# A change to a kernel

A Trainium2 kernel in raw Bass. Each change is traced through the code before it is run; then its result is given, and at the end why.

## The inputs

From the reference program:

~~~python
D_MODEL = 1024
BATCH = 1
SEQ = 128
DEPTH = 1
DEC_BATCH = 1
DEC_SEQ = 512
PAST_LEN = 128
GRID_W = 64
D_CONV = D_MODEL // 2
CONV_GROUPS = 8
CONV_WIDTH = 3
GLA_HEADS = 4
GLA_DV = (D_MODEL - D_CONV) // GLA_HEADS
GLA_DK = GLA_DV // 2
GLA_DK_TOT = GLA_HEADS * GLA_DK
GLA_DV_TOT = GLA_HEADS * GLA_DV
GLA_LOW_RANK = 16
GLA_TAU = 16.0
GLA_CHUNK = 64
N_EXPERTS = 16
EC_CAPACITY_FACTOR = 2
D_EXPERT = 1024
N_MOD = 6
EPS = 1e-6
SPLIT_SIZES = (D_CONV, D_CONV, D_CONV, GLA_DK_TOT, GLA_DK_TOT, GLA_DV_TOT, GLA_DV_TOT, 2 * GLA_LOW_RANK)
P_TOT = 3 * D_CONV + 2 * GLA_DK_TOT + 2 * GLA_DV_TOT + 2 * GLA_LOW_RANK
kernel_name = "hybrid_conv_gla_ec_moe_diffusion_step"
_drawn_inputs = setup_inputs
def setup_inputs(seed: int = 0) -> dict:
    key = jax.random.key(seed)
    ks = jax.random.split(key, 24)
    nrm = lambda k, shape, s: jax.random.normal(k, shape, jnp.float32) * s
    D = D_MODEL
    return {
        "x_prompt": nrm(ks[0], (BATCH, SEQ, D), 1.0),
        "x_sample": nrm(ks[1], (DEC_BATCH, DEC_SEQ, D), 1.0),
        "state_gla_fwd": nrm(ks[2], (DEC_BATCH, DEPTH, GLA_HEADS, GLA_DK, GLA_DV), 0.5),
        "state_gla_bwd": nrm(ks[3], (DEC_BATCH, DEPTH, GLA_HEADS, GLA_DK, GLA_DV), 0.5),
        "c": nrm(ks[4], (DEC_BATCH, D), 1.0),
        "c_ctx": nrm(ks[5], (D,), 1.0),
        "w_mod": nrm(ks[6], (DEPTH, D, N_MOD * D), 0.5 * D ** -0.5),
        "b_mod": nrm(ks[7], (DEPTH, N_MOD * D), 0.02),
        "g_norm1": 1.0 + nrm(ks[8], (DEPTH, D), 0.02),
        "g_norm2": 1.0 + nrm(ks[9], (DEPTH, D), 0.02),
        "w_in": nrm(ks[10], (DEPTH, D, P_TOT), D ** -0.5),
        "w_conv": nrm(ks[11], (DEPTH, CONV_WIDTH, D_CONV), CONV_WIDTH ** -0.5),
        "b_conv": nrm(ks[12], (DEPTH, D_CONV), 0.02),
        "w_a_up_f": nrm(ks[13], (DEPTH, GLA_LOW_RANK, GLA_DK_TOT), GLA_LOW_RANK ** -0.5),
        "b_a_f": 1.0 + nrm(ks[14], (DEPTH, GLA_DK_TOT), 0.5),
        "w_a_up_b": nrm(ks[15], (DEPTH, GLA_LOW_RANK, GLA_DK_TOT), GLA_LOW_RANK ** -0.5),
        "b_a_b": 1.0 + nrm(ks[16], (DEPTH, GLA_DK_TOT), 0.5),
        "g_gla_norm": 1.0 + nrm(ks[17], (DEPTH, GLA_HEADS, GLA_DV), 0.02),
        "w_out": nrm(ks[18], (DEPTH, D, D), D ** -0.5),
        "w_router": nrm(ks[19], (DEPTH, D, N_EXPERTS), D ** -0.5),
        "w_gate": nrm(ks[20], (DEPTH, N_EXPERTS, D, D_EXPERT), D ** -0.5),
        "w_up": nrm(ks[21], (DEPTH, N_EXPERTS, D, D_EXPERT), D ** -0.5),
        "w_down": nrm(ks[22], (DEPTH, N_EXPERTS, D_EXPERT, D), D_EXPERT ** -0.5),
        "g_final": 1.0 + nrm(ks[23], (D,), 0.02),
    }
def setup_inputs(seed=0):
    import zlib
    import numpy as np
    out = dict(_drawn_inputs(seed))
    spreads = {}
    factors = {'state_gla_fwd': 8.0,
     'state_gla_bwd': 8.0,
     'g_norm2': 7.779,
     'b_conv': 8.0,
     'g_gla_norm': 8.0,
     'g_final': 2.898}
    for name, (base, spread) in spreads.items():
        noise = np.random.default_rng([zlib.crc32(name.encode()), seed]).standard_normal(out[name].shape)
        drawn = base * np.exp(spread * noise) if base else spread * noise
        out[name] = __import__('jax').numpy.asarray(drawn.astype(out[name].dtype))
    for name, factor in factors.items():
        out[name] = (out[name] * factor).astype(out[name].dtype)
    return out
~~~

## The kernel

This version passes the check below. Parts that the changes do not touch are left out, as marked.

~~~python
from contextlib import ExitStack
import concourse.bass as bass
from concourse import mybir
F32 = mybir.dt.float32
F32R = mybir.dt.float32r
U32 = mybir.dt.uint32
I32 = mybir.dt.int32
ALU = mybir.AluOpType
ACT = mybir.ActivationFunctionType
AX = mybir.AxisListType
P = 128
D = 1024
KC = D // P
# ... lines 14 to 19 left out
H, DK, DV = 4, 64, 128
# ... lines 21 to 26 left out
SLOTS = CAP_L + CAP_C
# ... lines 28 to 31 left out
R_ALL = 104
# ... lines 33 to 36 left out
SLOT = 4 * D * 4
RING = 229368 // 32 * 32 - RING_SLOTS * SLOT
# ... lines 39 to 41 left out
A_GFIN = A_G2B + 8192
# ... lines 43 to 71 left out
B_ADD = B_GFC + 1024
assert B_ADD + 1024 <= RING and W_XR + 8192 <= RING
PAD = 32
# ... lines 75 to 81 stand in the diff
    jobs += ["xb0", "att0", "att1", "mod8", "xb1", "modT8", "rb", "o0", "att2", "rbT", "o1", "att3", "oT0", "xb2"]
    jobs += ["oT1", "o2", "att4", "xb3", "o3", "oT2", "g1_0", "o4", "oT3", "g1_1", "oT4"]
    jobs += ["wo0", "wo1", "x2T0", "x2T1", "lg0", "wo2", "lg1", "x2T2", "wo3", "lg2", "x2T3", "lg3", "pT", "wo4", "g2_0", "g2_1", "x2T4", "ixT", "lg4", "pTc", "ixTc", "pcT"]
    return jobs
KV_PAIRS = [(0, 7), (1, 6), (2, 5), (3, 4), (8, 9)]
JOBS = first_phase_jobs()
OPENED = ["q0", "q1", "k0"]
LATE = ["wo0", "oT4", "wo1", "x2T0", "wo2", "x2T1", "lg0", "lg1", "wo3", "x2T2", "lg2", "wo4", "x2T3", "lg3", "pT"]
HELD = {"q0": "modT3", "q1": "modT3", "k0": "modT3", "mod5": "la2", "wo4": "pT"}
FORCED = {"g2_0": 2, "g2_1": 1, "x2T4": 2, "ixT": 0, "lg4": 3, "pTc": 1, "ixTc": 3, "pcT": 1}
PAIR, BEFORE = {}, {}
def claims_in_order():
    names = JOBS[:JOBS.index("mod1")] + OPENED
    names += [n for n in JOBS[JOBS.index("mod1"):JOBS.index("wo0")] if n not in OPENED and n not in LATE]
    return names + LATE + JOBS[JOBS.index("wo4") + 1:]
CLAIMS = claims_in_order()
def place_jobs():
    last = [None] * 4
    at = CLAIMS.index
# ... lines 101 to 110 left out
assert sorted(CLAIMS) == sorted(JOBS)
MOD_ORDER = [0, 2, 1, 3, 4, 9, 5, 10, 6, 11, 7, 8]
UNITS = ["mod0", "mod2", "qk", "mod1", "mod3", "v", "mod4", "mod9", "mod5", "xc", "xv", "mod10", "mod6", "og", "mod11",
         "mod7", "xb", "mod8", "wo0", "wo1"]
# ... lines 115 to 121 stand in the diff
    n = UNITS.index(name)
    return PLACES[n], PLACES[:n].count(PLACES[n])
def last_job(unit):
    return CHUNK_JOBS[unit][3] if unit in CHUNK_JOBS else "wo4" if unit[:2] == "wo" else unit
def job(name):
    return JOBS.index(name)
def build(nc, x_prompt, x_sample, s_fwd, s_bwd, c, c_ctx, w_mod, b_mod, g_norm1, g_norm2, w_in, w_conv, b_conv,
          w_a_up_f, b_a_f, w_a_up_b, b_a_b, g_gla_norm, w_out, w_router, w_gate, w_up, w_down, g_final,
          y_prompt, y_sample, new_f, new_b):
    ctx = ExitStack()
    with ctx:
        def at(name, offset, shape, dt=F32):
            return nc.alloc_sbuf_tensor_at(name, shape, dt, offset=offset)
        def sem(name):
            return ctx.enter_context(nc.semaphore(name))
# ... lines 137 to 146 left out
        ident = small("ident", [P, P])
        param = small("param", [P, R_ALL + 24])
# ... lines 149 to 185 left out
        p1w = [at(f"p1w{i}", RING + slot * SLOT, [P, KC, 512]) for i, slot in enumerate(P1_SLOTS)]
        p1w.append(at("p1w5", W_HI, [P, KC, 512]))
        p1w.append(at("p1w6", A_X, [P, KC, 512]))
        w_lo = [at(f"w_lo{i}", RING + P1_SLOTS[i] * SLOT, [P, KC, 512], F32R) for i in range(2)]
# ... lines 190 to 209 left out
        param_rows = at("param_rows", A_GFIN + 1024, [R_ALL, P])
        second_rows = at("second_rows", A_GFIN + 1536, [6, 512])
# ... lines 212 to 247 left out
        pairs = [ctx.enter_context(nc.psum_tensor(f"pair{i}", [P, 2 * 512], F32)) for i in range(4)]
        names = """job_done prm_in tail_in decay_in st_in const_ready mask_ready param_ready silu_ready o_root
            silu_zero decay_zero modrow_ready mod_sum mod_ready scale_ready ss_ready root_ready
            xr_ready hT_low hT_high raw_even raw_odd hT_hi_ready hT_ready whi_ready wlo_ready yThi_ready yTlo_ready alow_ready qk_first qk_second abs_ready min_ready softplus_ready cum_ready
# ... lines 252 to 254 left out
            smax_ready probs_ready probsT_ready selr_ready idx_ready wo4_read x2c_ready rootc_ready xrc_ready xs_ctx xTc_done xTp_first xT_first state_out fin_state dve_chain act_chain
# ... lines 256 to 259 left out
        (job_done, prm_in, tail_in, decay_in, st_in, const_ready, mask_ready, param_ready, silu_ready, o_root,
         silu_zero, decay_zero, modrow_ready, mod_sum, mod_ready, scale_ready, ss_ready, root_ready,
         xr_ready, hT_low, hT_high, raw_even, raw_odd, hT_hi_ready, hT_ready, whi_ready, wlo_ready, yThi_ready, yTlo_ready, alow_ready, qk_first, qk_second, abs_ready, min_ready, softplus_ready, cum_ready,
# ... lines 263 to 265 left out
         exp_ready, smax_ready, probs_ready, probsT_ready, selr_ready, idx_ready, wo4_read, x2c_ready, rootc_ready, xrc_ready, xs_ctx, xTc_done, xTp_first, xT_first, state_out, fin_state, dve_chain,
         act_chain, pool_chain, gu_used, dl_done, d_used, xTp_done, xT_lat, xT_ctx, xT_zero, gul_done, silu_lat, silu_ctx,
         act_l_ready, act_c_ready, aTp_l, aTp_c, aT_ready, aTc_ready, yl_ready, yc_ready, yl_added, yc_added, sums_in,
         left_in, last_added, last_ready, last_sq, last_sum, last_root, last_out, tables_ready, pad_ready,
# ... lines 270 to 280 stand in the diff
        for t in range(NT):
            read_by[f"xT{t}"] = [(hT_low, t + 1), (hT_high, t + 1)]
            read_by[f"v{t}"] = [(v_sb_ready, t + 1)]
            read_by[f"att{t}"] = [(att_ready, 2 * (t + 1))]
            read_by[f"o{t}"] = [(o_sq, t + 1), (o_norm, t + 1)]
            read_by[f"oT{t}"] = [(yb_ready, t + 1)]
            read_by[f"wo{t}"] = [(wo_read, 2 * t + 2)]
            read_by[f"x2T{t}"] = [(h2_low, t + 1), (h2_high, t + 1)]
            read_by[f"lg{t}"] = [(lg_ready, t + 1)]
        read_by["wo4"] = [(wo4_read, 2)]
        read_by["rb"] = [(rb_ready, 1)]
        read_by["rbT"] = [(rbT_ready, 1)]
        read_by["pTc"] = [(probsT_ready, 2)]
        read_by["ixT"] = [(idx_ready, 1)]
        read_by["ixTc"] = [(idx_ready, 2)]
        read_by["pcT"] = [(idx_ready, 3)]
        for i, n in enumerate(("q0", "q1", "k0", "k1")):
            read_by[n] = [(qk_first, i + 1), (qk_second, i + 1)]
        for h in range(H):
            read_by[f"la{h}"] = [(abs_ready, h + 1), (min_ready, h + 1)]
            read_by[f"ks{h}"] = [(ksT_ready, h + 1)]
# ... lines 302 to 313 left out
        def rounded(unit):
            return wo_hi[int(unit[2])] if unit[:2] == "wo" else w_hi
        def tile(t):
            return slice(t * P, (t + 1) * P)
        def tokens_raw(k):
            return raw[k // (KC // 2)][:, k % (KC // 2), :]
        def claim(pe, name):
            if BEFORE[name]:
                for signal, value in read_by[BEFORE[name]]:
                    pe.wait_ge(signal, value)
            return pairs[PAIR[name]]
# ... lines 325 to 327 left out
        def result(eng, name):
            eng.wait_ge(job_done, job(name) + 1)
            return pairs[PAIR[name]]
# ... lines 331 to 338 left out
        def in_fours(rows):
            return rows.rearrange("p (j q) -> p j q", j=4)
# ... lines 341 to 345 left out
        def _(sp):
            def load_unit(n):
                name = UNITS[n]
                place, turns = unit_place(name)
                if turns:
                    last = max(i for i in range(n) if PLACES[i] == place)
                    sp.wait_ge(job_done, job(last_job(UNITS[last])) + 1)
                if name.startswith("mod"):
                    src = w_mod[0, :, 512 * int(name[3:]):512 * (int(name[3:]) + 1)]
                elif name.startswith("wo"):
# ... lines 356 to 362 stand in the diff
            sp.dma_start(param_rows[R_BA:R_BA + H, 0:DK], b_a_f[0].rearrange("(h d) -> h d", d=DK)).then_inc(prm_in, 16)
            sp.dma_start(param_rows[R_BA:R_BA + H, DK:P], b_a_b[0].rearrange("(h d) -> h d", d=DK)).then_inc(prm_in, 16)
            for t in range(NT):
                src = x_sample[0, tile(t), :] if t < NT - 1 else x_prompt[0]
# ... lines 367 to 372 stand in the diff
            for r in range(0, P, 2 * LR):
                sp.dma_start(w_decay[r:r + LR, :, 0:DK], w_a_up_f[0].rearrange("r (h d) -> r h d", d=DK)
                             ).then_inc(decay_in, 16)
                sp.dma_start(w_decay[r + LR:r + 2 * LR, :, DK:P], w_a_up_b[0].rearrange("r (h d) -> r h d", d=DK)
# ... lines 377 to 382 stand in the diff
            for n in range(UNITS.index("mod4"), UNITS.index("xb")):
                load_unit(n)
# ... lines 385 to 387 left out
            for n in range(UNITS.index("xb"), UNITS.index("wo1")):
# ... lines 389 to 392 left out
            load_unit(UNITS.index("wo1"))
            sp.wait_ge(job_done, job("o4") + 1)
            for t in range(NT):
                src = x_sample[0, tile(t), :] if t < NT - 1 else x_prompt[0]
                sp.dma_start(x_sb[:, t, :], src).then_inc(x_in[t], 16)
            def load_rows(n):
# ... lines 399 to 401 left out
                src = w[0, e, half * 512:(half + 1) * 512, :]
                sp.dma_start(ring[n % TURNS].rearrange("p k n -> p (k n)"), src.rearrange("(p k) n -> p (k n)", p=P)
# ... lines 404 to 447 left out
        def _(pool):
# ... lines 449 to 557 left out
        def _(act):
# ... lines 559 to 564 left out
            for r0, src in (
                (R_BMOD, b_mod[0].rearrange("(r p) -> r p", p=P)),
                (R_G1, g_norm1[0].rearrange("(r p) -> r p", p=P)),
                (R_G2, g_norm2[0].rearrange("(r p) -> r p", p=P)),
                (R_CONV, w_conv[0].rearrange("w (r p) -> (w r) p", p=P)),
# ... lines 570 to 577 stand in the diff
                         param[:, R_C:R_C + 2 * KC].rearrange("p (v k) -> p v k", v=2), ACT.Silu
                         ).then_inc(silu_ready, 1)
            act.wait_ge(const_ready, 1)
            a.activation(smax[:, 0, 0:1], one_col[:, 0:1], ACT.Sqrt)
            def mod_row(u):
                pp = result(act, f"mod{u}")
                i = MOD_ORDER.index(u)
                if i >= 2:
                    act.wait_ge(job_done, job(f"modT{MOD_ORDER[i - 2]}") + 1)
                a.activation(mod_rows[:, i % 2, :], pp[:, 0:512], ACT.Copy).then_inc(modrow_ready, 1)
# ... lines 588 to 597 left out
            for t in range(NT):
                pp = result(act, f"xT{t}")
                a.activation(raw[0][:, :, tile(t)], pp[:, 0:512].rearrange("p (k n) -> p k n", n=P), ACT.Copy
                             ).then_inc(hT_low, 1)
# ... lines 602 to 616 stand in the diff
                                       scale=scale1[:, k, v:v + 1])
                ins.then_inc(raw_odd, 1)
            def tokens_hi(k):
                act.wait_ge(raw_odd if k % 2 else raw_even, k // 2 + 1)
# ... lines 621 to 644 stand in the diff
                    ins = a.activation(split(dst[d * DK:(d + 1) * DK, 2 * int(name[1]), :]), halves(pp[0:DK, :]), ACT.Copy)
                ins.then_inc(qk_first, 1)
            def decay(h):
                pp = result(act, f"la{h}")
                if h:
                    act.wait_ge(ks_ready, h)
                a.activation(split(work_b[:, :]), halves(pp), ACT.Abs, bias=param[:, R_BA + h:R_BA + h + 1]
# ... lines 652 to 662 left out
            def ks_turn(h):
                pp = result(act, f"ks{h}")
                a.activation(ksT[:, :, h, :], pp[:, 0:T].rearrange("p (t n) -> p t n", n=P), ACT.Copy
                             ).then_inc(ksT_ready, 1)
            def values(t):
                pp = result(act, f"v{t}")
                a.activation(v_sb[:, t, :], pp[:, 0:512], ACT.Copy).then_inc(v_sb_ready, 1)
            def conv_input(j):
                pp = result(act, f"xc{j}")
                a.activation(split(u_sb[:, j, :]), halves(pp), ACT.Copy).then_inc(xc_ready, 1)
# ... lines 673 to 702 left out
            def centre_tap(j):
                act.wait_ge(u_ready, j + 1)
                a.activation(yT[:, j, :], u_sb[:, j, :], ACT.Identity,
                             scale=param[:, R_CONV + CH + j:R_CONV + CH + j + 1],
                             bias=param[:, R_BCONV + j:R_BCONV + j + 1]).then_inc(conv_mid, 1)
# ... lines 708 to 723 left out
            def gate_row(name, v, dst, ready):
                pp = result(act, name)
                a.activation(dst[:, v, :], pp[:, :], ACT.Copy).then_inc(ready, 1)
            def key_values(i):
                pp = result(act, f"kv{i}")
                for half, n in enumerate(KV_PAIRS[i]):
                    f_dst = final_state[0:DK] if n == NCH - 1 else None if n == NCH_LAT - 1 else states[0:DK, n + 1]
                    b_dst = final_state[DK:P] if n == NCH_LAT else None if n == 0 else states[DK:P, n - 1]
                    src = pp[:, 512 * half:512 * half + 512].rearrange("p (h n) -> p h n", h=H)
# ... lines 733 to 762 left out
            def mixed_hi(t):
# ... lines 764 to 766 left out
                a.activation(yT_hi[:, t % 2, :, :], yT[:, :, tile(t)], ACT.Copy).then_inc(yThi_ready, 1)
# ... lines 768 to 791 left out
            def h2_turn(t, half=0):
# ... lines 793 to 795 left out
                rows = slice(KC // 2 * half, KC // 2 * half + KC // 2)
                a.activation(h2T[t % 2][:, rows, :], pp[:, 512 * half:512 * half + 512].rearrange("p (k n) -> p k n", n=P),
                             ACT.Copy).then_inc((h2_low, h2_high)[half], 1)
# ... lines 799 to 807 left out
            def ctx_half(half):
# ... lines 809 to 811 left out
                a.activation(xr[:, 0, cols], pp[:, cols], ACT.Copy).then_inc(wo4_read, 1)
# ... lines 813 to 851 left out
            def expert(e, k):
# ... lines 853 to 861 left out
                else:
# ... lines 863 to 867 left out
                    for t in (0, 1, 4):
                        act.wait_ge(*((fin_ready, t + 1) if t < 3 else (fin_pool, 2)))
                        a.activation(x_sb[:, t, :], x_sb[:, t, :], ACT.Copy, scale=rms[:, 5, t:t + 1]).then_inc(fin_scaled, 1)
# ... lines 871 to 875 left out
            for kind, (y, left) in enumerate(((y_l, left_l), (y_c, left_c))):
# ... lines 877 to 883 left out
        def _(dve):
            v = nc.vector
            steps = [0]
            def link(ins):
                steps[0] += 1
# ... lines 889 to 895 stand in the diff
                                            op0=ALU.mult, op1=ALU.mult))
                link(v.scalar_tensor_tensor(out=r[:, 4, cols], in0=mean, scalar=EPS, in1=r[:, 4, cols],
# ... lines 898 to 925 left out
            def modulation(u):
                pp = result(dve, f"modT{u}")
                src = pp[:, 0:512].rearrange("p (j g r) -> p j r g", j=4, g=4)[:, :, 0:2, :]
                cols = slice(4 * u, 4 * u + 4)
                v.tensor_reduce(mod[:, cols, :], src, AX.X, ALU.add).then_inc(mod_sum, 1)
                dve.wait_ge(mod_sum, MOD_ORDER.index(u) + 1)
                bias = second[:, u - 6, :] if 6 <= u < 10 else param[:, R_BMOD + 4 * u:R_BMOD + 4 * u + 4]
                v.tensor_tensor(mod[:, cols, :], mod[:, cols, :], bias.unsqueeze(2).to_broadcast([P, 4, 2]),
                                ALU.add).then_inc(mod_ready, 1)
            def scales(dst, chunk, g_row, u, lo, hi):
                dve.wait_ge(mod_ready, u)
                v.scalar_tensor_tensor(out=dst[:, lo:hi, :], in0=mod[:, chunk + lo:chunk + hi, :], scalar=1.0,
                                       in1=param[:, g_row + lo:g_row + hi].unsqueeze(2).to_broadcast([P, hi - lo, 2]),
                                       op0=ALU.add, op1=ALU.mult).then_inc(scale_ready, 1)
            dve.wait_ge(root_ready, 1)
            inverse_of(rms, slice(0, NT), EPS)
            for t in range(NT):
                v.tensor_scalar(xn[:, t, :], x_sb[:, t, :], rms[:, 5, t:t + 1], None, ALU.mult).then_inc(xr_ready, 1)
            for t in range(NT):
                pp = result(dve, f"xT{t}")
                v.tensor_copy(raw[1][:, :, tile(t)], pp[:, 512:1024].rearrange("p (k n) -> p k n", n=P)
                              ).then_inc(hT_high, 1)
            dve.wait_ge(param_ready, 1)
            modulation(0)
            modulation(2)
            splits = [0]
# ... lines 952 to 961 stand in the diff
            dve.wait_ge(hT_high, NT)
            def modulated(k):
                for i, cols in enumerate((slice(0, T_LAT), slice(T_LAT, T))):
# ... lines 965 to 967 left out
            def tokens_lo(k):
                dve.wait_ge(hT_hi_ready, k + 1)
# ... lines 970 to 992 stand in the diff
                    ins = v.tensor_copy(split(dst[d * DK:(d + 1) * DK, 2 * int(name[1]) + 1, :]), halves(pp[DK:P, :]))
                ins.then_inc(qk_second, 1)
            def decay(h):
                pp = result(dve, f"la{h}")
                dve.wait_ge(abs_ready, h + 1)
                v.tensor_scalar(split(work_a[:, :]), halves(pp), param[:, R_BA + h:R_BA + h + 1], 0.0,
# ... lines 999 to 1001 left out
                link(v.tensor_tensor(work_a[:, :], work_a[:, :], work_b[:, :], ALU.subtract))
# ... lines 1003 to 1015 left out
                v.tensor_tensor(chunks(work_a[DK:P, :]),
                                work_b[DK:P, 0:T:C].unsqueeze(2).to_broadcast([DK, NCH, C]),
                                chunks(work_b[DK:P, :]), ALU.subtract).then_inc(diff_ready, 1)
# ... lines 1019 to 1025 left out
            split_lo("v", 0)
            q_k("q1", qd)
            split_lo("v", 1)
            q_k("k0", kd)
            split_lo("v", 2)
            pp = result(dve, "alow")
            v.tensor_copy(split(a_lowT[:, :]), halves(pp)).then_inc(alow_ready, 1)
            q_k("k1", kd)
            split_lo("v", 3)
            dve.wait_ge(mask_ready, 4)
            decay(0)
# ... lines 1037 to 1042 stand in the diff
            split_lo("xc", 3)
            decay(2)
            split_lo("xv", 0)
            split_lo("xv", 1)
            modulation(5)
            split_lo("xv", 2)
            split_lo("xv", 3)
            modulation(10)
            def gated_input(j):
                pp = result(dve, f"xv{j}")
# ... lines 1053 to 1055 left out
            def side_taps(j):
                dve.wait_ge(conv_mid, j + 1)
                w0 = param[:, R_CONV + j:R_CONV + j + 1]
                w2 = param[:, R_CONV + 2 * CH + j:R_CONV + 2 * CH + j + 1]
# ... lines 1060 to 1093 left out
            def state(n, d):
                rows = slice(0, DK) if d == 0 else slice(DK, P)
# ... lines 1096 to 1160 left out
            def mixed_lo(t):
                dve.wait_ge(yThi_ready, t + 1)
                v.tensor_tensor(yT_lo[:, :, tile(t)], yT[:, :, tile(t)], yT_hi[:, t % 2, :, :].bitcast(F32),
                                ALU.subtract).then_inc(yTlo_ready, 1)
# ... lines 1165 to 1176 left out
            for half in range(2):
                rows = slice(4 * half, 4 * half + 4)
# ... lines 1179 to 1194 left out
            split_lo("wo0", 2)
# ... lines 1196 to 1198 left out
            split_lo("wo0", 3)
# ... lines 1200 to 1205 left out
            for j in range(4):
                split_lo("wo1", j)
            gated(4)
# ... lines 1209 to 1215 stand in the diff
            ins.then_inc(wscaled_ready, 1)
            def high_chunks(t):
                pp = result(dve, f"x2T{t}")
# ... lines 1219 to 1222 left out
            def router_row(t):
                pp = result(dve, f"lg{t}")
                v.scalar_tensor_tensor(out=logits[:, t, :], in0=pp[:, 0:E], scalar=rms[:, 5, t:t + 1],
                                       in1=shift_rows[:, vec(t), :], op0=ALU.mult, op1=ALU.add).then_inc(lg_ready, 1)
            for t in range(NT - 1):
# ... lines 1228 to 1231 left out
                for half in range(2):
                    cols = slice(512 * half, 512 * half + 512)
# ... lines 1234 to 1250 left out
            def softmax(lo, hi, turn):
# ... lines 1252 to 1257 left out
                dve.wait_ge(exp_ready, turn)
# ... lines 1259 to 1264 left out
                if turn == 1:
                    v.tensor_copy(probs_half[:, :], pp[0:48, 0:2 * P]).then_inc(probsT_ready, 1)
                else:
                    v.tensor_copy(probsT[:, lo * P:hi * P], pp[0:E, 0:P]).then_inc(probsT_ready, 1)
                dve.wait_ge(probsT_ready, turn)
# ... lines 1270 to 1324 left out
            def tokens(e, k):
# ... lines 1326 to 1328 left out
                src = pairs[2][:, :].rearrange("p (b n) -> p b n", b=2)[:, :, 0:4 * SLOTS].rearrange(
# ... lines 1330 to 1332 left out
                v.tensor_tensor(dst, src, by(scale2[:, :, 1:2]), ALU.mult).then_inc(xT_ctx, 1)
# ... lines 1334 to 1406 left out
            for b in range(2):
                v.tensor_copy(add_l[64 * b:64 * b + 64, :].rearrange("p (c n) -> p c n", c=2),
                              ident[64 * b:64 * b + 64, 64 * b:64 * b + 64].unsqueeze(1).to_broadcast([64, 2, 64]))
            for b in range(4):
                v.tensor_copy(add_c[32 * b:32 * b + 32, :].rearrange("p (c n) -> p c n", c=4),
                              ident[32 * b:32 * b + 32, 32 * b:32 * b + 32].unsqueeze(1).to_broadcast([32, 4, 32]))
# ... lines 1413 to 1421 left out
        @block.tensor
        def _(pe):
            mm, turn = nc.tensor.matmul, nc.tensor.transpose
            def unit_wait(name):
                place, turns = unit_place(name)
                pe.wait_ge(p1_full[place], 16 * (turns + 1))
                return p1w[place]
            done = [0]
            def end(ins, name):
                assert JOBS[done[0]] == name, (JOBS[done[0]], name)
# ... lines 1432 to 1444 stand in the diff
                pp = claim(pe, f"mod{u}")
                for k in range(KC):
                    g = 32 * (k % 4)
                    ins = mm(pp[g:g + 32, 0:512], silu_c[:, k, :], w[:, k, :], start=k < 4, stop=k >= 4)
                end(ins, f"mod{u}")
            def mod_turn(u):
                i = MOD_ORDER.index(u)
                pe.wait_ge(modrow_ready, i + 1)
                pp = claim(pe, f"modT{u}")
                for j in range(4):
                    cols = slice(j, 512, 4) if 6 <= u < 10 else tile(j)
                    ins = turn(pp[:, tile(j)], mod_rows[:, i % 2, cols], ident[:, :])
                end(ins, f"modT{u}")
            def turn_tile(t):
                pe.wait_ge(*((x2_ready, 2 * t + 2) if t < NT - 1 else (x2c_ready, 2)))
# ... lines 1460 to 1466 stand in the diff
                end(ins, "rb")
            def shift_spread():
                pe.wait_ge(rb_ready, 1)
                pp = claim(pe, "rbT")
                for i in range(2):
                    ins = mm(pp[:, i * E:(i + 1) * E], ident[0:2, i:i + 1].to_broadcast([2, P]), shifted[:, :],
                             start=True, stop=True)
                end(ins, "rbT")
            def fours(k):
                return slice(512 * (k // 4) + k % 4, 512 * (k // 4) + 512, 4)
            def turn_rows(name, ready, rows, part=tile):
                pe.wait_ge(xr_ready, ready)
                pp = claim(pe, name)
                for k in range(KC):
                    ins = turn(pp[:, tile(k)], rows[:, part(k)], ident[:, :])
                end(ins, name)
            def passes(w_hi_part, w_lo_part, tokens_hi_part, tokens_lo_part):
                return ((w_hi_part, tokens_hi_part), (w_hi_part, tokens_lo_part), (w_lo_part, tokens_hi_part))
            def project(name, unit, j):
                pe.wait_ge(wlo_ready, SPLITS.index((unit, j)) + 1)
                pp = claim(pe, name)
                end(project_rows(pp, unit, j, range(KC)), name)
            def project_rows(pp, unit, j, rows):
                lo = w_lo[unit_place(unit)[0]]
                for k in rows:
                    for i, (w, h) in enumerate(passes(w_hi[:, k, tile(j)], lo[:, k, tile(j)], hT_hi[:, k, :],
                                                      hT_lo[:, k, :])):
                        for s in range(2):
                            ins = mm(pp[:, s * 512:s * 512 + HALF], w, h[:, s * HALF:(s + 1) * HALF],
                                     start=k == 0 and i == 0, stop=k == KC - 1 and i == 2)
                return ins
            def low_rank():
                pe.wait_ge(tail_in, 16)
                pp = claim(pe, "alow")
                for s in range(2):
                    tok = slice(s * HALF, (s + 1) * HALF)
                    for k in range(KC):
                        g = 32 * (k % 4)
                        ins = mm(pp[g:g + 32, s * 512:s * 512 + HALF], w_tail[:, k, :], tokens_raw(k)[:, tok],
                                 start=k < 4, stop=k >= 4)
# ... lines 1507 to 1513 stand in the diff
                             start=True, stop=True)
                end(ins, f"la{h}")
            def values(t):
                lo = w_lo[unit_place("v")[0]]
                pp = claim(pe, f"v{t}")
                for s in range(2):
                    pe.wait_ge(wlo_ready, SPLITS.index(("v", 2 * s + 1)) + 1)
                    cols = slice(256 * s, 256 * s + 256)
                    for k in range(KC):
                        for i, (w, h) in enumerate(passes(w_hi[:, k, cols], lo[:, k, cols],
                                                          hT_hi[:, k, tile(t)], hT_lo[:, k, tile(t)])):
                            ins = mm(pp[:, cols], h, w, start=k == 0 and i == 0, stop=k == KC - 1 and i == 2)
                end(ins, f"v{t}")
            def turn_ks(h):
                pe.wait_ge(ks_ready, h + 1)
                pp = claim(pe, f"ks{h}")
                for t in range(NT):
                    ins = turn(pp[:, tile(t)], ks_row[:, h % 2, tile(t)], ident[:, :])
                end(ins, f"ks{h}")
            turn_params()
            pe.wait_ge(ss_ready, 3)
            for _ in range(14):
                mm(pairs[PAIR["xT2"]][:, 0:P], ident[:, :], ident[:, :], start=True, stop=True)
            for t in range(NT):
                turn_rows(f"xT{t}", t + 1, xn[:, t])
            mod_products(0)
# ... lines 1540 to 1567 stand in the diff
            project("k1", "qk", 3)
            log_decay(0)
            values(0)
            values(1)
            log_decay(1)
            mod_products(4)
            values(2)
            mod_products(9)
# ... lines 1576 to 1581 stand in the diff
            mod_turn(9)
            log_decay(2)
            project("xc0", "xc", 0)
# ... lines 1585 to 1600 left out
            def key_values(i):
                pp = claim(pe, f"kv{i}")
# ... lines 1603 to 1680 left out
            def output_projection(t, half, rows=range(KC)):
                pe.wait_ge(yTlo_ready, t + 1)
                pe.wait_ge(wlo_ready, SPLITS.index((f"wo{half}", 3)) + 1)
# ... lines 1684 to 1722 left out
            def turn_probs(name, turns, tiles):
                pe.wait_ge(probs_ready, turns)
# ... lines 1725 to 1731 left out
            def turn_indices(name, turns):
                pe.wait_ge(selr_ready, turns)
# ... lines 1734 to 1876 left out
def kernel(**inputs):
# ... lines 1878 to 1882 left out
    for name in _INS:
        a = np.ascontiguousarray(inputs[name])
        arrays[f"in_{name}"] = a
        args.append(nc.dram_tensor(f"in_{name}", a.shape, mybir.dt.from_np(a.dtype), kind="ExternalInput").ap())
    for i, shape in enumerate(_OUTS):
        args.append(nc.dram_tensor(f"out_{i}", shape, F32, kind="ExternalOutput").ap())
# ... lines 1889 to 1891 left out
~~~

## The check

Each version is built for the chip and then run in the instruction-level simulator with its race detector on. The run must end, and the outputs must be finite and agree with the reference within bounds. A version can fail by a data race, a semaphore race, a deadlock, NaN or inf, wrong values, a read of memory that it has not written, or a refusal by the build. The simulator fills memory that was never written with NaN and refuses most reads of bytes that still belong to an earlier tile.

## Change 1, to the kernel above

~~~diff
--- before.py
+++ after.py
@@ -75,7 +75,7 @@
 def first_phase_jobs():
     jobs = ["prm"] + [f"xT{t}" for t in range(NT)] + ["mod0", "mod2", "modT0", "modT2"]
     jobs += ["mod1", "mod3", "modT1", "modT3", "q0", "q1", "k0", "alow", "k1", "la0"]
-    jobs += ["v0", "v1", "la1", "mod4", "v2", "mod9", "v3", "v4", "mod5", "ks0", "ks1", "modT4", "modT9", "la2"]
+    jobs += ["v0", "v1", "la1", "mod4", "v2", "mod9", "v3", "v4", "mod5", "prm2", "ks0", "ks1", "modT4", "modT9", "la2"]
     jobs += ["xc0", "xc1", "modT5", "xc2", "mod10", "xc3", "ks2", "modT10"]
     jobs += ["xv0", "la3", "xv1", "mod6", "xv2", "modT6", "xv3", "mod11", "ks3"]
     jobs += ["og0", "modT11", "mod7", "kv0", "kv1", "og1", "kv2", "kv3", "og2", "modT7", "kv4", "og3"]
@@ -115,7 +115,9 @@
 PLACES = [2, 5, 0, 1, 4, 1, 6, 0, 6, 0, 1, 6, 6, 0, 6, 1, 1, 0, 0, 1]
 IN_COLS = {"xb": 0, "xc": 512, "xv": 1024, "qk": 1536, "v": 2048, "og": 2560}
 CHUNK_UNITS = ["qk", "v", "xc", "xv", "og", "xb"]
-SPLITS = [(name, j) for name in CHUNK_UNITS + ["wo0", "wo1"] for j in range(4)]
+QK_PARTS = {"qk0": slice(0, KC // 2), "qk1": slice(KC // 2, KC)}
+SPLITS = [(part, j) for part in QK_PARTS for j in range(3)] + [("qk", 3)]
+SPLITS += [(name, j) for name in CHUNK_UNITS[1:] + ["wo0", "wo1"] for j in range(4)]
 CHUNK_JOBS = {"qk": ("q0", "q1", "k0", "k1"), "v": ("v4",) * 4,
               **{name: tuple(f"{name}{j}" for j in range(4)) for name in ("xc", "xv", "xb", "og")}}
 def unit_place(name):
@@ -270,11 +272,12 @@
          fss_ready, froot_ready, gfin_in, fin_ready, fin_out, fin_out_c, finv_ready, fin_scaled, fin_pool) = [sem(n) for n in names]
         x_in = [sem(f"x_in{t}") for t in range(NT)]
         sums_back = [sem(f"sums_back{t}") for t in range(NT)]
-        p1_full = [sem(f"p1_full{i}") for i in range(7)]
+        p1_full = {i: sem(f"p1_full{i}") for i in sorted(set(PLACES))}
+        qk_low_in = sem("qk_low_in")
         w_full = [sem(f"w_full{i}") for i in range(TURNS)]
         xs_full = [sem(f"xs_full{i}") for i in range(2)]
         hn_out = [sem(f"hn_out{i}") for i in range(2)]
-        read_by = {"prm": [(param_ready, 1)], "alow": [(alow_ready, 1)], "pT": [(probsT_ready, 1)]}
+        read_by = {"prm": [(param_ready, 1)], "prm2": [(param_ready, 2)], "alow": [(alow_ready, 1)], "pT": [(probsT_ready, 1)]}
         for i, u in enumerate(MOD_ORDER):
             read_by[f"mod{u}"] = [(modrow_ready, i + 1)]
             read_by[f"modT{u}"] = [(mod_sum, i + 1)]
@@ -356,7 +359,9 @@
                     src = w_out[0, :, 512 * int(name[2:]):512 * (int(name[2:]) + 1)]
                 else:
                     src = w_in[0, :, IN_COLS[name]:IN_COLS[name] + 512]
-                sp.dma_start(p1w[place][:, :, :], src.rearrange("(k p) n -> p k n", p=P)).then_inc(p1_full[place], 16)
+                rows = QK_PARTS["qk0"] if name == "qk" else slice(0, KC)
+                sp.dma_start(p1w[place][:, rows, :], src.rearrange("(k p) n -> p k n", p=P)[:, rows, :]
+                             ).then_inc(qk_low_in if name == "qk" else p1_full[place], 16)
             sp.dma_start(param_rows[R_C:R_C + KC, :], c[0].rearrange("(r p) -> r p", p=P)).then_inc(prm_in, 16)
             sp.dma_start(param_rows[R_C + KC:R_C + 2 * KC, :], c_ctx.rearrange("(r p) -> r p", p=P)).then_inc(prm_in, 16)
             sp.dma_start(param_rows[R_GLA:R_GLA + H, :], g_gla_norm[0]).then_inc(prm_in, 16)
@@ -367,6 +372,10 @@
                 sp.dma_start(x_sb[:, t, :], src).then_inc(x_in[t], 16)
             for n in range(UNITS.index("v")):
                 load_unit(n)
+            place, rows = unit_place("qk")[0], QK_PARTS["qk1"]
+            sp.dma_start(p1w[place][:, rows, :],
+                         w_in[0, :, IN_COLS["qk"]:IN_COLS["qk"] + 512].rearrange("(k p) n -> p k n", p=P)[:, rows, :]
+                         ).then_inc(p1_full[place], 16)
             sp.dma_start(w_tail[:, :, :], w_in[0, :, P_TOT - 2 * LR:].rearrange("(k p) n -> p k n", p=P)
                          ).then_inc(tail_in, 16)
             sp.wait_ge(decay_zero, 1)
@@ -377,6 +386,8 @@
                              ).then_inc(decay_in, 16)
             sp.dma_start(w_router_sb.rearrange("p (h j) n -> p h (j n)", h=2),
                          w_router[0].rearrange("(h p j) n -> p h (j n)", p=P, j=4)).then_inc(decay_in, 16)
+            sp.dma_start(second_rows[0:4, :], b_mod[0, 512 * 6:512 * 10].rearrange("(u n) -> u n", n=512)).then_inc(decay_in, 16)
+            sp.dma_start(second_rows[4:6, :], g_norm2[0].rearrange("(u n) -> u n", n=512)).then_inc(decay_in, 16)
             load_unit(UNITS.index("v"))
             sp.wait_ge(ss_ready, NT)
             sp.wait_ge(xr_ready, NT)
@@ -570,8 +581,6 @@
                 (R_BCONV, b_conv[0].rearrange("(r p) -> r p", p=P)),
             ):
                 act.dma_start(param_rows[r0:r0 + src.shape[0], :], src).then_inc(prm_in, 16)
-            act.dma_start(second_rows[0:4, :], b_mod[0, 512 * 6:512 * 10].rearrange("(u n) -> u n", n=512)).then_inc(prm_in, 16)
-            act.dma_start(second_rows[4:6, :], g_norm2[0].rearrange("(u n) -> u n", n=512)).then_inc(prm_in, 16)
             act.wait_ge(param_ready, 1)
             act.wait_ge(silu_zero, 1)
             a.activation(silu_c[:, :, 0:2].rearrange("p k v -> p v k"),
@@ -602,15 +611,18 @@
             mod_row(0)
             mod_row(2)
             def split_hi(name, j):
+                rows = QK_PARTS[name] if name in QK_PARTS else slice(0, KC)
+                low = name == "qk0"
+                name = "qk" if name in QK_PARTS else name
                 place, turns = unit_place(name)
-                act.wait_ge(p1_full[place], 16 * (turns + 1))
+                act.wait_ge(*((qk_low_in, 16) if low else (p1_full[place], 16 * (turns + 1))))
                 if name[:2] == "wo":
                     act.wait_ge(job_done, job(f"xb{j}" if name == "wo0" else "xb3") + 1)
                 elif name == "qk":
                     act.wait_ge(job_done, job("mod2") + 1)
                 else:
                     act.wait_ge(job_done, job(CHUNK_JOBS[CHUNK_UNITS[CHUNK_UNITS.index(name) - 1]][j]) + 1)
-                a.activation(rounded(name)[:, :, tile(j)], p1w[place][:, :, tile(j)], ACT.Copy).then_inc(whi_ready, 1)
+                a.activation(rounded(name)[:, rows, tile(j)], p1w[place][:, rows, tile(j)], ACT.Copy).then_inc(whi_ready, 1)
             def modulated(k):
                 for v, cols in enumerate((slice(0, T_LAT), slice(T_LAT, T))):
                     ins = a.activation(tokens_raw(k)[:, cols], tokens_raw(k)[:, cols], ACT.Identity, bias=mod[:, k, v:v + 1],
@@ -621,24 +633,26 @@
                 a.activation(hT_hi[:, k, :], tokens_raw(k), ACT.Copy).then_inc(hT_hi_ready, 1)
             act.wait_ge(hT_low, NT)
             act.wait_ge(hT_high, NT)
+            split_hi("qk0", 0)
+            split_hi("qk0", 1)
             act.wait_ge(scale_ready, 1)
             modulated(1)
             tokens_hi(0)
-            split_hi("qk", 0)
             tokens_hi(1)
-            split_hi("qk", 1)
-            split_hi("qk", 2)
+            split_hi("qk0", 2)
             modulated(3)
             tokens_hi(2)
             tokens_hi(3)
             mod_row(1)
-            split_hi("qk", 3)
             mod_row(3)
+            for j in range(3):
+                split_hi("qk1", j)
             act.wait_ge(scale_ready, 2)
             for k in (4, 6):
                 modulated(k + 1)
                 tokens_hi(k)
                 tokens_hi(k + 1)
+            split_hi("qk", 3)
             def q_k(name, dst):
                 pp = result(act, name)
                 for d in range(2):
@@ -889,7 +903,7 @@
                 ins.then_inc(dve_chain, 1)
                 dve.wait_ge(dve_chain, steps[0])
             pp = result(dve, "prm")
-            v.tensor_copy(param[:, :], pp[:, 0:R_ALL + 24]).then_inc(param_ready, 1)
+            v.tensor_copy(param[:, 0:R_ALL], pp[:, 0:R_ALL]).then_inc(param_ready, 1)
             def inverse_after(r, cols, mean, ready=None):
                 link(v.reciprocal(r[:, 3, cols], r[:, 2, cols]))
                 link(v.scalar_tensor_tensor(out=r[:, 4, cols], in0=r[:, 3, cols], scalar=-0.5, in1=r[:, 3, cols],
@@ -952,10 +966,12 @@
             def split_lo(name, j):
                 assert SPLITS[splits[0]] == (name, j)
                 splits[0] += 1
+                rows = QK_PARTS[name] if name in QK_PARTS else slice(0, KC)
+                name = "qk" if name in QK_PARTS else name
                 place = unit_place(name)[0]
                 dve.wait_ge(whi_ready, splits[0])
-                v.tensor_tensor(w_lo[place][:, :, tile(j)], p1w[place][:, :, tile(j)],
-                                rounded(name)[:, :, tile(j)].bitcast(F32), ALU.subtract).then_inc(wlo_ready, 1)
+                v.tensor_tensor(w_lo[place][:, rows, tile(j)], p1w[place][:, rows, tile(j)],
+                                rounded(name)[:, rows, tile(j)].bitcast(F32), ALU.subtract).then_inc(wlo_ready, 1)
             scales(scale1, KC, R_G1, 2, 0, KC // 2)
             dve.wait_ge(scale_ready, 1)
             dve.wait_ge(hT_low, NT)
@@ -970,23 +986,28 @@
                 v.tensor_tensor(hT_lo[:, k, :], tokens_raw(k), hT_hi[:, k, :].bitcast(F32), ALU.subtract
                                 ).then_inc(hT_ready, 1)
             modulated(0)
+            split_lo("qk0", 0)
+            tokens_lo(0)
+            split_lo("qk0", 1)
+            tokens_lo(1)
             modulated(2)
-            tokens_lo(0)
-            split_lo("qk", 0)
-            tokens_lo(1)
-            split_lo("qk", 1)
-            split_lo("qk", 2)
+            split_lo("qk0", 2)
             tokens_lo(2)
             tokens_lo(3)
-            split_lo("qk", 3)
             modulation(1)
             modulation(3)
             scales(scale1, KC, R_G1, 4, KC // 2, KC)
             dve.wait_ge(scale_ready, 2)
             modulated(4)
+            split_lo("qk1", 0)
+            tokens_lo(4)
+            split_lo("qk1", 1)
+            split_lo("qk1", 2)
             modulated(6)
-            for k in range(4, KC):
-                tokens_lo(k)
+            tokens_lo(5)
+            tokens_lo(6)
+            tokens_lo(7)
+            split_lo("qk", 3)
             def q_k(name, dst):
                 pp = result(dve, name)
                 for d in range(2):
@@ -1037,6 +1058,9 @@
             decay(1)
             split_lo("xc", 0)
             split_lo("xc", 1)
+            pp = result(dve, "prm2")
+            v.tensor_copy(param[:, R_ALL:R_ALL + 24], pp[:, 0:24]).then_inc(param_ready, 1)
+            dve.wait_ge(param_ready, 2)
             modulation(4)
             modulation(9)
             split_lo("xc", 2)
@@ -1209,7 +1233,7 @@
             dve.wait_ge(g1_ready, 2)
             dve.wait_ge(job_done, job("oT4") + 1)
             dve.wait_ge(scale_ready, 3)
-            dve.wait_ge(decay_in, 144)
+            dve.wait_ge(decay_in, 176)
             for i in range(2):
                 ins = v.tensor_tensor(w_scaled[:, :, i, :], w_router_sb[:, :, :],
                                       scale2[:, :, i:i + 1].to_broadcast([P, KC, E]), ALU.mult)
@@ -1432,13 +1456,16 @@
                 done[0] += 1
                 ins.then_inc(job_done, 1)
             def turn_params():
-                pe.wait_ge(prm_in, 192)
+                pe.wait_ge(prm_in, 160)
                 pe.wait_ge(const_ready, 1)
                 pp = claim(pe, "prm")
-                turn(pp[:, 0:R_ALL], param_rows[:, :], ident[0:R_ALL, 0:R_ALL])
+                end(turn(pp[:, 0:R_ALL], param_rows[:, :], ident[0:R_ALL, 0:R_ALL]), "prm")
+            def turn_second_params():
+                pe.wait_ge(decay_in, 176)
+                pp = claim(pe, "prm2")
                 for j in range(4):
-                    ins = turn(pp[:, R_ALL + 6 * j:R_ALL + 6 * j + 6], second_rows[:, j:512:4], ident[0:6, 0:6])
-                end(ins, "prm")
+                    ins = turn(pp[:, 6 * j:6 * j + 6], second_rows[:, j:512:4], ident[0:6, 0:6])
+                end(ins, "prm2")
             def mod_products(u):
                 w = unit_wait(f"mod{u}")
                 pe.wait_ge(silu_ready, 1)
@@ -1460,7 +1487,7 @@
                 turn_rows(f"x2T{t}", NT, x_sb[:, t], fours)
             def shift_products():
                 pe.wait_ge(mod_ready, 10)
-                pe.wait_ge(decay_in, 144)
+                pe.wait_ge(decay_in, 176)
                 pp = claim(pe, "rb")
                 for k in range(KC):
                     ins = mm(pp[0:2, 0:E], mod[:, 3 * KC + k, :], w_router_sb[:, k, :], start=k == 0, stop=k == KC - 1)
@@ -1507,7 +1534,7 @@
                 end(ins, "alow")
             def log_decay(h):
                 pe.wait_ge(alow_ready, 1)
-                pe.wait_ge(decay_in, 144)
+                pe.wait_ge(decay_in, 176)
                 pp = claim(pe, f"la{h}")
                 for s in range(2):
                     ins = mm(pp[:, s * 512:s * 512 + HALF], w_decay[:, h, :], a_lowT[:, s * HALF:(s + 1) * HALF],
@@ -1540,28 +1567,29 @@
             mod_products(2)
             mod_turn(0)
             mod_turn(2)
-            opened = []
-            for j, name in enumerate(OPENED):
-                opened.append(claim(pe, name))
-                pe.wait_ge(wlo_ready, SPLITS.index(("qk", j)) + 1)
-                for k in range(2):
-                    pe.wait_ge(hT_ready, k + 1)
-                    project_rows(opened[j], "qk", j, (k,))
+            opened = [claim(pe, name) for name in OPENED]
+            for _ in range(14):
+                mm(opened[0][:, 0:P], ident[:, :], ident[:, :], start=True, stop=True)
+            def opened_rows(j, k):
+                pe.wait_ge(wlo_ready, SPLITS.index((("qk0", "qk1")[k // 4], j)) + 1)
+                pe.wait_ge(hT_ready, k + 1)
+                return project_rows(opened[j], "qk", j, (k,))
+            opened_rows(0, 0)
+            opened_rows(1, 0)
             mod_products(1)
-            pe.wait_ge(hT_ready, 3)
-            project_rows(opened[0], "qk", 0, (2,))
+            opened_rows(0, 1)
+            opened_rows(1, 1)
+            opened_rows(2, 0)
+            opened_rows(2, 1)
             mod_products(3)
-            project_rows(opened[1], "qk", 1, (2,))
+            opened_rows(0, 2)
             mod_turn(1)
+            opened_rows(1, 2)
             mod_turn(3)
-            project_rows(opened[2], "qk", 2, (2,))
-            pe.wait_ge(hT_ready, 4)
-            for j in range(3):
-                project_rows(opened[j], "qk", j, (3,))
-            for k in range(4, KC):
-                pe.wait_ge(hT_ready, k + 1)
+            opened_rows(2, 2)
+            for k in range(3, KC):
                 for j, name in enumerate(OPENED):
-                    ins = project_rows(opened[j], "qk", j, (k,))
+                    ins = opened_rows(j, k)
                     if k == KC - 1:
                         end(ins, name)
             low_rank()
@@ -1576,6 +1604,7 @@
             values(3)
             values(4)
             mod_products(5)
+            turn_second_params()
             turn_ks(0)
             turn_ks(1)
             mod_turn(4)
~~~

### Trace

1. Hunks in order.
- JOBS: `prm2` inserted between `mod5` and `ks0`.
- SPLITS: `qk0` and `qk1` for j 0..2, then `("qk", 3)`, then the other units.
- Semaphores: `p1_full` becomes a dict over used places; `qk_low_in` is new; `read_by["prm2"]` is `(param_ready, 2)`.
- SP: the qk load is cut into rows 0..3 and 4..7; two `second_rows` loads move from the ACT queue to SP and count on `decay_in`.
- ACT: `split_hi` takes row parts, and the calls are reordered.
- DVE: `prm` copies 104 columns; `split_lo` takes row parts and is reordered; a `prm2` copy is added; 144 becomes 176.
- PE: `prm_in` 192 becomes 160; `turn_second_params` is new; the opened rows are reordered; 14 warm matmuls are added.

2. DMA counts. Two loads of 16 leave `prm_in`: 192 - 32 = 160. For `decay_in`, `range(0, P, 2 * LR)` with LR 16 gives r = 0, 32, 64, 96, two loads each, so 128; the router makes 144, and the two new loads 176. The three printed waits (`shift_products`, `log_decay`, the `w_scaled` block) and `turn_second_params` all ask for the full 176. The Trainium skill's DMA page warns that a partial sum shared by DMAs in flight proves nothing; 160 and 176 are totals, so the counts close.

3. Place 0. PLACES puts qk at 0, with turns 0. Does the low load disturb `p1_full[0]`? It increments `qk_low_in`, and the high load alone brings `p1_full[0]` to 16. The next place-0 unit is mod9 (index 7), turns 1, waiting for 32, and its load waits for `last_job("qk")` = k1. k1 uses all eight rows, so both halves were consumed. PLACES never contains 3; the dict has keys 0, 1, 2, 4, 5, 6, and every printed index comes from PLACES. One semaphore goes and one comes, so the number is unchanged.

4. `split_hi` waits. qk0 waits `qk_low_in` 16 and `job("mod2") + 1`, since place 5 and the high part share `W_HI`. qk1 waits `p1_full[0]` 16. `("qk", 3)` reads all rows but waits only `p1_full[0]` 16: are rows 0..3 in? ACT passed `qk_low_in` 16 earlier in the same stream, so yes. `w_lo[0]` sits on the bytes of `p1w[0]`; DVE overwrites rows 0..3 while the high DMA may be writing rows 4..7. The row slices are disjoint. `split_lo` waits `whi_ready`, hence follows ACT's read of the same part. Both engines use the order qk0 0, 1, 2, qk1 0, 1, 2, qk 3, equal to SPLITS; the assertion tests the name before it is renamed. Column 3 is outside `tile(0..2)`, so it is still raw when ACT reads it.

5. ACT/DVE cycles. ACT: two qk0 splits (`whi_ready` 2), `scale_ready` 1, `modulated(1)`, `tokens_hi(0)` needing `raw_even` 1. DVE gives that in `modulated(0)` before any split wait. DVE then takes `split_lo("qk0", 0)`, `tokens_lo(0)`, split 1, `tokens_lo(1)`, which need `hT_hi_ready` 2, reached by ACT without another DVE event. DVE does `modulated(2)`; ACT's third split gives `whi_ready` 3; `tokens_hi(2)` gets `raw_even` 2. In the second half ACT issues qk1 splits (`whi_ready` 6) before `scale_ready` 2. DVE does `modulated(4)`, split, `tokens_lo(4)` on `hT_hi_ready` 5, two splits, `modulated(6)`; ACT's `tokens_hi(6)` needs `raw_even` 4, just given. The last split has `whi_ready` 7. No cycle between these two.

6. PE against them. `opened_rows(0, 0)` needs `wlo_ready` 1 and `hT_ready` 1; `(1, 0)` needs `wlo_ready` 2. Both come from DVE before it waits for mod1. `(2, 1)` needs 3 and 2; `(0, 2)` needs `hT_ready` 3; all precede DVE's `modulation(1)`. mod1 and mod3 are issued before ACT's `mod_row` results are needed by `mod_turn(1)`. DVE's `modulation(1)` and `modulation(3)` lead to `scale_ready` 2, and the PE needs `hT_ready` 5 only at k = 4, after both turns. Jobs end mod1, mod3, modT1, modT3, q0, q1, k0, as JOBS says. k1 needs `wlo_ready` 7, after low_rank.

7. PSUM in the opened group. Does the warm-up corrupt it? The warm matmuls write columns 0:128 of `opened[0]` after its claim, with `start` and `stop`. `opened_rows(0, 0)` then begins with `start=True` at i = 0 in each bank, discarding them. The Trainium skill on TensorE states that matmuls complete in program order. Three opened jobs lie in separately claimed pairs, so interleaving k does not clear another group's bits. Each j still gets k = 0, 1, 2, then 3..7 once. `ident` was awaited through `const_ready`. Claims keep their former order: q0, q1, k0 before mod1.

8. `prm2` data. Each transpose takes six rows of 128 strided columns and gives [128, 6] at 6j: 24 columns written, 24 read by DVE into `param[:, 104:128]`. `param_ready` goes to 2, and DVE waits for 2 before `modulation(4)` and `modulation(9)`. The printed bias lines use `second` only for 6 <= u < 10; u = 9 is the first in MOD_ORDER, after this copy. Readers released by `param_ready` 1 use columns below 104 in the printed lines (R_C, R_BA, R_CONV). Writer and readers touch distinct columns.

9. Longer life of `second_rows`: 2048 bytes at `A_GFIN + 1536`, now read after mod5. Does a phase-one write land there? `p1w6` takes 16384 bytes from `A_X`; its mod4 load waits `ss_ready` and `xr_ready`. The intervening offsets are left out, so overlap with it or with scratch cannot be excluded by the printed lines. Nothing printed writes these bytes in that interval.

10. `prm2` slot. PE order mod5, prm2, ks0 agrees with JOBS, and `CLAIMS` derives from JOBS. A later claim of its pair waits `param_ready` 2. DVE reads it after `split_lo("xc", 1)` and before `modulation(4)`, so it does not need modT4 itself. It does need ACT's xc splits; their position among `mod_row(5)` and `ks_turn` is left out, as is the allocator. A cycle would arise if ACT, ahead of its xc 1 split, awaited the job that the pair passes to or any later job on the PE. xc splits need only v4 and the xc load, which follows mod9: both precede prm2 on PE. No cycle follows from the printed lines.

11. Weighing. The counts, split order, opened products and new transpose all close. The riskiest new access is the late read of `second_rows`; its arrival is closed by `pe.wait_ge(decay_in, 176)`, and its use by `dve.wait_ge(param_ready, 2)`. The remaining doubts are unseen memory sharing and the slot cycle around prm2, neither shown. The forecast is a pass.

Verdict before the run: it passes the check (chance of passing: 77 in 100).

### Result

The version passed the check. It also gave the right result on a Trainium2 chip.

## Why change 1 passed

A near version failed with a semaphore race:

~~~text
SemaphoreRace: Activation (I-810) waits for semaphore $236 p1_full0 >= 16, which can be met by SP (I-177) (incremented it to 16) and also by SP (I-180) (incremented it to 32): on hardware the wait may pass after either.
~~~

From that version to this one:

~~~diff
--- before.py
+++ after.py
@@ -124,7 +124,4 @@
     n = UNITS.index(name)
     return PLACES[n], PLACES[:n].count(PLACES[n])
-def loads_of(unit):
-    place, turns = unit_place(unit)
-    return turns + 1 + (place == unit_place("qk")[0])
 def last_job(unit):
     return CHUNK_JOBS[unit][3] if unit in CHUNK_JOBS else "wo4" if unit[:2] == "wo" else unit
@@ -276,5 +273,6 @@
         x_in = [sem(f"x_in{t}") for t in range(NT)]
         sums_back = [sem(f"sums_back{t}") for t in range(NT)]
-        p1_full = [sem(f"p1_full{i}") for i in range(7)]
+        p1_full = {i: sem(f"p1_full{i}") for i in sorted(set(PLACES))}
+        qk_low_in = sem("qk_low_in")
         w_full = [sem(f"w_full{i}") for i in range(TURNS)]
         xs_full = [sem(f"xs_full{i}") for i in range(2)]
@@ -363,5 +361,6 @@
                     src = w_in[0, :, IN_COLS[name]:IN_COLS[name] + 512]
                 rows = QK_PARTS["qk0"] if name == "qk" else slice(0, KC)
-                sp.dma_start(p1w[place][:, rows, :], src.rearrange("(k p) n -> p k n", p=P)[:, rows, :]).then_inc(p1_full[place], 16)
+                sp.dma_start(p1w[place][:, rows, :], src.rearrange("(k p) n -> p k n", p=P)[:, rows, :]
+                             ).then_inc(qk_low_in if name == "qk" else p1_full[place], 16)
             sp.dma_start(param_rows[R_C:R_C + KC, :], c[0].rearrange("(r p) -> r p", p=P)).then_inc(prm_in, 16)
             sp.dma_start(param_rows[R_C + KC:R_C + 2 * KC, :], c_ctx.rearrange("(r p) -> r p", p=P)).then_inc(prm_in, 16)
@@ -614,8 +613,8 @@
             def split_hi(name, j):
                 rows = QK_PARTS[name] if name in QK_PARTS else slice(0, KC)
-                loads = 1 if name == "qk0" else loads_of(name[:2] if name in QK_PARTS else name)
+                low = name == "qk0"
                 name = "qk" if name in QK_PARTS else name
                 place, turns = unit_place(name)
-                act.wait_ge(p1_full[place], 16 * loads)
+                act.wait_ge(*((qk_low_in, 16) if low else (p1_full[place], 16 * (turns + 1))))
                 if name[:2] == "wo":
                     act.wait_ge(job_done, job(f"xb{j}" if name == "wo0" else "xb3") + 1)
@@ -1450,5 +1449,5 @@
             def unit_wait(name):
                 place, turns = unit_place(name)
-                pe.wait_ge(p1_full[place], 16 * loads_of(name))
+                pe.wait_ge(p1_full[place], 16 * (turns + 1))
                 return p1w[place]
             done = [0]
~~~

The easiest place to break was the qk load, now cut into two DMAs that SP issues with no wait for the first to complete before the second. `.then_inc(qk_low_in if name == "qk" else p1_full[place], 16)` gives rows 0..3 their own semaphore, so `p1_full[0] >= 16` can be met only by the high load: mod9's load, the next to count there, waits for k1. `split_hi` for qk0 waits `(qk_low_in, 16)`, the later parts `16 * (turns + 1)`, which is 16.

In the near version both halves counted on `p1_full[0]`, and qk0 waited `16 * loads` with `loads = 1`. The message names that wait: "p1_full0 >= 16", which SP's I-177 (to 16) or I-180 (to 32) may meet. The two instructions are the low and the high load: in that version these are the first two to count on `p1_full[0]`. The deciding rule is the one behind the message: an increment that a `>=` wait did not count, and that can meet it in place of one that it counted, must be ordered after the wait or after the increments that it counted, and here the high load's was ordered after neither. The DMA page gives the chip's reason: two DMAs in flight on one semaphore can fill the count with part of each, so 16 does not show that rows 0..3 landed.

The other counts hold: `prm_in` 192 - 32 = 160, and `decay_in` 128 + 16 + 32 = 176, all waited for in full.

The trace in hindsight. Step 3 decided it, with step 4: "the high load alone brings `p1_full[0]` to 16", while qk0 waits on `qk_low_in`. Step 2 cited the DMA page's warning about shared counts but applied it only to `prm_in` and `decay_in`; for the qk load the separate semaphore was read off correctly without naming the race it prevents. Steps 9 and 10 rested on left-out offsets and the left-out allocator; the pass settles in the simulator that `second_rows` survives until `prm2` and that no slot cycle arises. The right result on the chip is a separate run, which shows no harm there but does not prove the orderings.

To carry over. When one load is cut into two DMAs in flight together and a consumer waits for the first part alone, check that the part has its own semaphore: a shared count of 16 can be met by increments of either DMA.
